# A change to a kernel

A Trainium2 kernel in raw Bass. Each change is traced through the code before it is run; then its result is given, and at the end why.

## The inputs

From the reference program:

~~~python
D_MODEL = 2048
BATCH = 1
SEQ = 256
DEPTH = 1
MLA_HEADS = 8
MLA_Q_RANK = 512
MLA_KV_RANK = 256
MLA_NOPE = 128
MLA_ROPE = 64
MLA_V = 128
ROPE_THETA = 10000.0
Q_BLOCK = 128
GLA_HEADS = 4
GLA_DK = D_MODEL // 2 // GLA_HEADS
GLA_DV = D_MODEL // GLA_HEADS
GLA_GATE_RANK = 16
GLA_TAU = 16.0
GLA_CHUNK = 64
D_FF = 5632
CONV_WIDTH = 3
EPS = 1e-6
IN_SIZES = (MLA_Q_RANK, MLA_KV_RANK, MLA_ROPE,
            GLA_HEADS * GLA_DK, GLA_HEADS * GLA_DK, GLA_HEADS * GLA_DV,
            GLA_GATE_RANK, GLA_HEADS * GLA_DV,
            D_MODEL, D_MODEL)
IN_OFFSETS = tuple(int(v) for v in np.cumsum(IN_SIZES)[:-1])
D_IN = int(sum(IN_SIZES))
kernel_name = 'hybrid_mla_gla_convffn_block'
_drawn_inputs = setup_inputs
def setup_inputs(seed: int = 0) -> dict:
    key = jax.random.key(seed)
    ks = jax.random.split(key, 24)
    def dense(k, shape):
        return jax.random.normal(k, (DEPTH,) + shape, jnp.float32) * (shape[0] ** -0.5)
    def gain(k, n):
        return 1.0 + 0.02 * jax.random.normal(k, (DEPTH, n), jnp.float32)
    def bias(k, n):
        return 0.01 * jax.random.normal(k, (DEPTH, n), jnp.float32)
    return {
        'x': jax.random.normal(ks[0], (BATCH, SEQ, D_MODEL), jnp.float32),
        'c': jax.random.normal(ks[1], (BATCH, D_MODEL), jnp.float32),
        'positions': jnp.broadcast_to(jnp.arange(SEQ, dtype=jnp.int32), (BATCH, SEQ)),
        'w_ada': dense(ks[2], (D_MODEL, 6 * D_MODEL)),
        'b_ada': bias(ks[3], 6 * D_MODEL),
        'g_pre_mix': gain(ks[4], D_MODEL),
        'w_in': dense(ks[5], (D_MODEL, D_IN)),
        'g_q_lat': gain(ks[6], MLA_Q_RANK),
        'w_q_up': dense(ks[7], (MLA_Q_RANK, MLA_HEADS * (MLA_NOPE + MLA_ROPE))),
        'g_kv_lat': gain(ks[8], MLA_KV_RANK),
        'w_kv_up': dense(ks[9], (MLA_KV_RANK, MLA_HEADS * (MLA_NOPE + MLA_V))),
        'w_gla_gate_up': dense(ks[10], (GLA_GATE_RANK, GLA_HEADS * GLA_DK)),
        'b_gla_gate': bias(ks[11], GLA_HEADS * GLA_DK),
        'g_gla_out': gain(ks[12], GLA_DV),
        'w_branch_a': dense(ks[13], (MLA_HEADS * MLA_V, D_MODEL)),
        'w_branch_b': dense(ks[14], (GLA_HEADS * GLA_DV, D_MODEL)),
        'w_mix_out': dense(ks[15], (D_MODEL, D_MODEL)),
        'g_post_mix': gain(ks[16], D_MODEL),
        'g_pre_ffn': gain(ks[17], D_MODEL),
        'w_ffn_up': dense(ks[18], (D_MODEL, 2 * D_FF)),
        'conv_w': jax.random.normal(ks[19], (DEPTH, CONV_WIDTH, 2 * D_FF), jnp.float32) * (CONV_WIDTH ** -0.5),
        'conv_b': bias(ks[20], 2 * D_FF),
        'w_ffn_down': dense(ks[21], (D_FF, D_MODEL)),
        'g_post_ffn': gain(ks[22], D_MODEL),
    }
def setup_inputs(seed=0):
    import zlib
    import numpy as np
    out = dict(_drawn_inputs(seed))
    spreads = {}
    factors = {'g_q_lat': 8.0,
     'g_kv_lat': 8.0,
     'b_gla_gate': 8.0,
     'g_gla_out': 27.17,
     'g_post_mix': 5.118,
     'g_pre_ffn': 13.495,
     'conv_b': 31.135,
     'g_post_ffn': 22.482}
    for name, (base, spread) in spreads.items():
        noise = np.random.default_rng([zlib.crc32(name.encode()), seed]).standard_normal(out[name].shape)
        drawn = base * np.exp(spread * noise) if base else spread * noise
        out[name] = __import__('jax').numpy.asarray(drawn.astype(out[name].dtype))
    for name, factor in factors.items():
        out[name] = (out[name] * factor).astype(out[name].dtype)
    return out
~~~

## The kernel

This version passes the check below. Parts that the changes do not touch are left out, as marked.

~~~python
from contextlib import ExitStack
import numpy as np
import concourse.bass as bass
from concourse import mybir
P = 128
F32 = mybir.dt.float32
F32R = mybir.dt.float32r
I32 = mybir.dt.int32
U8 = mybir.dt.uint8
ALU = mybir.AluOpType
ACT = mybir.ActivationFunctionType
AX = mybir.AxisListType.X
D = 2048
S = 256
NT = S // P
H = 8
NOPE, ROPE, VD = 128, 64, 128
QR, KVR = 512, 256
GH = 4
DK, DV = D // 2 // GH, D // GH
GR = 16
TAU = 16.0
FF = 5632
KT = D // P
EPS = 1e-6
THETA = 10000.0
C_Q = 0
C_KV = C_Q + QR
C_KR = C_KV + KVR
C_GQ = C_KR + ROPE
C_GK = C_GQ + GH * DK
C_GV = C_GK + GH * DK
C_LR = C_GV + GH * DV
C_OG = C_LR + GR
C_GA = C_OG + GH * DV
C_GB = C_GA + D
UC = 512
AC = 1024
RING = 4
ADA_BLOCK = D // P * (D // AC)
MLA_SCALE = float(NOPE + ROPE) ** -0.5
GLA_SCALE = float(DK) ** -0.5
LEVELS = 9
V_BADA, V_C, V_GPRE = 0, 96, 112
V_GQ, V_GKV, V_BGLA, V_GOUT, V_GFFN, V_CB = 128, 132, 134, 142, 146, 162
V_CW = 256
V_END = V_CW + 3 * 2 * FF // P
GROUPS = ([("misc", 8, 4), ("qlat", 8, 4)] + [("gq", 8, 4)] * 2
# ... lines 49 to 52 left out
def starts(name):
    u = t = p = 0
    a = 2 * ADA_BLOCK
    for kind, nu, nt in GROUPS:
        if kind == name:
            return u, t, p, a
        u, t, p = u + nu, t + nt, p + nu // 2 - 1
        if nu in (4, 8) and a < 6 * ADA_BLOCK:
            a += nu // 2
    return u, t, p, a
UNITS = starts("end")[0]
FIRST_OF = {g[0]: starts(g[0]) for g in GROUPS}
def level_masks():
    j, i = np.arange(P)[:, None], np.arange(P)[None, :]
    out = [i == j]
    for lv in range(1, LEVELS - 1):
        h = 1 << (lv - 1)
        out.append((i // (2 * h) == j // (2 * h)) & (j % (2 * h) < h) & (i % (2 * h) >= h))
    return np.concatenate(out, axis=1).astype(np.int32)
def constants():
    ident = np.eye(P, dtype=np.float32)
    rot = np.zeros((P, P), np.float32)
    for b in (0, ROPE):
        for m in range(ROPE // 2):
            rot[b + m + ROPE // 2, b + m] = -1.0
            rot[b + m, b + m + ROPE // 2] = 1.0
    q, k = np.arange(P)[:, None], np.arange(P)[None, :]
    causal = np.where(k <= q, 0.0, -1e30).astype(np.float32)
    inv = 1.0 / (np.float32(THETA) ** (np.arange(0, ROPE, 2, dtype=np.float32) / np.float32(ROPE)))
    inv = np.tile(inv.astype(np.float32), 4)[:, None]
    return np.ascontiguousarray(np.concatenate([ident, rot, causal, inv], axis=1))
def build(nc, ap, out):
# ... lines 85 to 88 left out
    with ctx:
        def sb(name, shape, dt):
            return ctx.enter_context(nc.sbuf_tensor(name, shape, dt))
        def sem(name):
            return ctx.enter_context(nc.semaphore(name))
# ... lines 94 to 100 left out
        ones = sb("ones", [P, P], F32)
        masks = sb("masks", [P, LEVELS - 1, P], U8)
        cos_t = sb("cos_t", [P, S], F32)
        sin_t = sb("sin_t", [P, S], F32)
# ... lines 105 to 112 left out
        def at(kb, name, shape, dt, size_kb):
            words = 1
            for n in shape[1:]:
                words *= n
            assert words * 4 <= size_kb * 1024 and (kb + size_kb) * 1024 <= cap_kb, name
            with nc.sbuf_tensor(name + "_before", [P, max(kb, 0) * 256 + 8], F32):
                with nc.sbuf_tensor(name, shape, dt) as t:
                    pass
            return t
# ... lines 122 to 126 left out
        B = 16
# ... lines 128 to 144 left out
        red = at(B + 37, "red", [P, 2, S], F32, 2)
        masks_i = at(B + 39, "masks_i", [P, LEVELS - 1, P], I32, 4)
        acc_2 = at(B + 128, "acc_2", [P, D], F32, 8)
        lat = at(B + 48, "lat", [P, 6, S], F32, 6)
# ... lines 149 to 163 left out
        w_gate = at(B + 48, "w_gate", [P, GH * DK], F32, 4)
        pre = at(B + 96, "pre", [P, 8, S], F32, 8)
        suf = at(B + 104, "suf", [P, 8, S], F32, 8)
        dec = at(B + 112, "dec", [P, 8, S], F32, 8)
        qk = at(B + 120, "qk", [P, 8, S], F32, 8)
# ... lines 169 to 191 left out
        brow_f = ytmp[:].rearrange("p a t -> p (a t)")
        ps = ctx.enter_context(nc.psum_tensor("ps", [P, 8, UC], F32))
        x_loaded, rows_loaded, const_loaded = sem("x_loaded"), sem("rows_loaded"), sem("const_loaded")
        first_rows_loaded, masks_loaded = sem("first_rows_loaded"), sem("masks_loaded")
        gate_w_loaded, post_loaded, x_again_loaded = sem("gate_w_loaded"), sem("post_loaded"), sem("x_again_loaded")
        post_f_loaded, bias_f_loaded, stored = sem("post_f_loaded"), sem("bias_f_loaded"), sem("stored")
        raw_loaded = [sem(f"raw_loaded{r}") for r in range(RING)]
        ada_loaded = [sem(f"ada_loaded{r}") for r in range(RING)]
        hi_done, lo_done = sem("hi_done"), sem("lo_done")
        pairs_used = sem("pairs_used")
        tile_ready = sem("tile_ready")
        tile_half = sem("tile_half")
        tile_empty = sem("tile_empty")
        ada_used = sem("ada_used")
        acc_zero = sem("acc_zero")
        mod_ready, mod_psum = sem("mod_ready"), sem("mod_psum")
        dve_step, act_step, pool_step = sem("dve_step"), sem("act_step"), sem("pool_step")
        setup_done = sem("setup_done")
        rows_t, vec_ready, c_ready = sem("rows_t"), sem("vec_ready"), sem("c_ready")
        ssq_x, rms_x, norm_x, xt_psum, xt_copied = (sem("ssq_x"), sem("rms_x"), sem("norm_x"), sem("xt_psum"),
                                                    sem("xt_copied"))
        recip_x, attn_zero = sem("recip_x"), sem("attn_zero")
        h_ready, h_hi, h_lo = sem("h_ready"), sem("h_hi"), sem("h_lo")
        angle_ready, table_ready = sem("angle_ready"), sem("table_ready")
        lat_squared, lat_summed, lat_rms, lat_normed, lat_hi, lat_lo = (
            sem("lat_squared"), sem("lat_summed"), sem("lat_rms"), sem("lat_normed"), sem("lat_hi"), sem("lat_lo"))
        rot_ready, rope_done = sem("rot_ready"), sem("rope_done")
        scores_ready, max_ready, exp_done, probs_ready = (sem("scores_ready"), sem("max_ready"), sem("exp_done"),
                                                          sem("probs_ready"))
        pt_ready, pt_copied, ctx_ready, ctx_hi, ctx_lo = (sem("pt_ready"), sem("pt_copied"), sem("ctx_ready"),
                                                          sem("ctx_hi"), sem("ctx_lo"))
        gate_psum, gate_pre, gate_soft, decay_ready = (sem("gate_psum"), sem("gate_pre"), sem("gate_soft"),
                                                       sem("decay_ready"))
        dec_ready, qk_ready, scan_ready, level_ready, level_taken = (
            sem("dec_ready"), sem("qk_ready"), sem("scan_ready"), sem("level_ready"), sem("level_taken"))
        og_psum, og_copied, og_squared, og_summed, og_rms, og_silu, og_gated, og_hi, og_lo = (
            sem("og_psum"), sem("og_copied"), sem("og_squared"), sem("og_summed"), sem("og_rms"), sem("og_silu"),
            sem("og_gated"), sem("og_hi"), sem("og_lo"))
        sig_done, mul_done, merged_ready, merged_hi, merged_lo = (
            sem("sig_done"), sem("mul_done"), sem("merged_ready"), sem("merged_hi"), sem("merged_lo"))
        gate_row, gg_ready = sem("gate_row"), sem("gg_ready")
        rms_y, x1_ready, ssq_1, rms_1, norm_1, x1t_psum, h2_ready, h2_hi, h2_lo = (
            sem("rms_y"), sem("x1_ready"), sem("ssq_1"), sem("rms_1"), sem("norm_1"), sem("x1t_psum"),
# ... lines 235 to 237 left out
        sum_f, rms_f, out_ready = sem("sum_f"), sem("rms_f"), sem("out_ready")
        def halves(t, h):
            v = t[:, :, :].rearrange("p d (b s h) -> p (d b) s h", s=2, h=h)
            return v[:, :, 0, :], v[:, :, 1, :]
        def spread(col, like):
            return col.to_broadcast(list(like.shape))
        class Steps:
            def __init__(self, eng, s):
                self.eng, self.s, self.n = eng, s, 0
            def mark(self, ins):
                ins.then_inc(self.s, 1)
                self.n = self.n + 1
            def wait(self):
                self.eng.wait_ge(self.s, self.n)
        block = ctx.enter_context(nc.Block())
        @block.sync
        def _(sp):
            def load_unit(u, r, src):
                if not isinstance(u, int) or u >= RING:
                    sp.wait_ge(lo_done, u - (RING - 1))
                sp.dma_start(raw[:, r], src).then_inc(raw_loaded[r], 16)
            def load_ada(a, r, src):
                if not isinstance(a, int) or a >= RING:
                    sp.wait_ge(ada_used, a - (RING - 1))
                sp.dma_start(ada[:, r], src).then_inc(ada_loaded[r], 16)
            def two_kt(w, row0, col0):
                return w[bass.ds(row0, 2 * P), bass.ds(col0, UC)].rearrange("(k p) n -> p k n", p=P)
            def ada_src(block_no, kt, half):
                return w_ada[bass.ds(kt * P, P), bass.ds(block_no * D + half * AC, AC)]
            def group(u0, nu, src, a0=None, a_block=None, a_kt=None, slot0=0):
                for j in range(nu):
                    load_unit(u0 + j, (slot0 + j) % RING, src(j))
                    if a0 is not None and j % 2 == 1:
                        n = j // 2
                        load_ada(a0 + n, n % RING, ada_src(a_block, a_kt + n // 2, n % 2))
            def small(dst, src, loaded=rows_loaded):
                sp.dma_start(dst, src).then_inc(loaded, 16)
            def as_rows(v):
                return v.rearrange("(r c) -> r c", c=P)
            def first_ada(half, i):
                for r in range(RING):
                    a = 2 * KT * half + 4 * i + r
                    load_ada(a, r, ada_src(r % 2, 2 * i + r // 2, half))
            def load_misc(j):
                r = j % RING
                rs = w_in[j * 2 * P:(j + 1) * 2 * P, :].rearrange("(k p) n -> p k n", p=P)
                if j >= RING:
                    sp.wait_ge(lo_done, j - (RING - 1))
                sp.dma_start(raw[:, r, :, 0:320], rs[:, :, C_KV:C_KV + 320]).then_inc(raw_loaded[r], 16)
                sp.dma_start(raw[:, r, :, 320:384], rs[:, :, C_KR:C_KR + ROPE]).then_inc(raw_loaded[r], 16)
                sp.dma_start(raw[:, r, :, 384:512], rs[:, :, C_LR:C_LR + P]).then_inc(raw_loaded[r], 16)
# ... lines 289 to 337 left out
            for n in range(4):
# ... lines 339 to 341 left out
                for k in range(2):
                    dst = raw[:, r, k, :].rearrange("p (h e) -> p h e", h=4)
                    sp.dma_start(dst, kvv[:, k, 4 * hh:4 * hh + 4, part * NOPE:part * NOPE + P])\
                        .then_inc(raw_loaded[r], 16)
            s0 = FIRST_OF["gk"][0] % RING
            u0, _, _, a0 = FIRST_OF["gk"]
            with sp.Fori(0, 2) as g:
                group(u0 + 8 * g, 8, lambda j: two_kt(w_in, 256 * j, C_GK + UC * g), a0 + 4 * g, 3, 8 + 2 * g, s0)
            sp.wait_ge(tile_ready, FIRST_OF["gk"][1])
            sp.dma_start(w_gate[0:GR, :], w_gla_gate_up).then_inc(gate_w_loaded, 16)
            u0, _, _, a0 = FIRST_OF["gv"]
            with sp.Fori(0, 2) as g:
                group(u0 + 8 * g, 8, lambda j: two_kt(w_in, 256 * j, C_GV + UC * g), a0 + 4 * g, 3, 12 + 2 * g, s0)
            with sp.Fori(2, 4) as g:
                group(u0 + 8 * g, 8, lambda j: two_kt(w_in, 256 * j, C_GV + UC * g), a0 + 4 * g, 4, 2 * g - 4, s0)
            u0, _, _, a0 = FIRST_OF["og"]
            with sp.Fori(0, 6) as g:
                group(u0 + 8 * g, 8, lambda j: two_kt(w_in, 256 * j, C_OG + UC * g), a0 + 4 * g, 4, 4 + 2 * g, s0)
            with sp.Fori(6, 12) as g:
                group(u0 + 8 * g, 8, lambda j: two_kt(w_in, 256 * j, C_OG + UC * g), a0 + 4 * g, 2, 2 * g - 12, s0)
            sp.wait_ge(og_psum, 8)
            sp.dma_start(gpost_m[:], g_post_mix[0:1, :].to_broadcast([P, D])).then_inc(post_loaded, 16)
            u0, _, _, a0 = FIRST_OF["ba"]
            with sp.Fori(0, 2) as g:
                for n in range(2):
                    group(u0 + 8 * g + 4 * n, 4, lambda j: two_kt(w_branch_a, 256 * j, 2 * UC * g + UC * n),
                          None, None, None, s0)
                    for m in range(2):
                        load_ada(a0 + 4 * g + 2 * n + m, 2 * n + m, ada_src(2, 12 + 2 * g + n, m))
# ... lines 371 to 404 left out
        def _(pe):
            mm = nc.tensor.matmul
            def tile_free(t):
                if not isinstance(t, int) or t >= 4:
                    pe.wait_ge(tile_empty, t - 3)
# ... lines 410 to 430 left out
            def feature_group(u0, t0, nu, moving, slot, kt0=0, moving_ready=None):
                for j in range(0, nu, 2):
                    feature_pair(u0 + j, t0, kt0 + 2 * j, j == nu - 2, moving, (slot + j) % RING, j == 0, moving_ready)
# ... lines 434 to 456 left out
            def mod_columns(n_block, used, bank=4):
                pe.wait_ge(ada_used, used)
                if n_block:
                    pe.wait_ge(mod_ready, n_block)
                for i in range(KT):
                    ins = mm(ps[:, bank, i:i + 1], acc[:, i * P:(i + 1) * P], ones[:, 0:1], start=True, stop=True)
                ins.then_inc(mod_psum, 1)
# ... lines 464 to 528 left out
            def rope_rotate():
                pe.wait_ge(tile_empty, FIRST_OF["kup"][1])
                pe.wait_ge(lat_rms, 1)
                for i in range(4):
                    mm(ps[:, 4 + i // 2, (i % 2) * S:(i % 2 + 1) * S], rot[:], q_rope_in[:, i, :], start=True, stop=True)
                mm(ps[:, 6, 0:S], rot[:], k_rope_in[:], start=True, stop=True).then_inc(rot_ready, 1)
# ... lines 535 to 547 left out
            def transpose_probs(h):
                pe.wait_ge(probs_ready, h + 1)
                if h:
                    pe.wait_ge(pt_copied, h)
                for i in range(3):
                    ins = nc.tensor.transpose(ps[:, 5, i * P:(i + 1) * P], probs[:, h % 3, i * P:(i + 1) * P], ident[:])
                ins.then_inc(pt_ready, 1)
            def context(h):
                pe.wait_ge(pt_copied, h + 1)
                if h:
                    pe.wait_ge(ctx_lo, h)
                else:
                    pe.wait_ge(tile_empty, FIRST_OF["gk"][1])
                hv = slice(h * VD, (h + 1) * VD)
                mm(ps[:, 6, 0:S], v_mla[:, 0, hv], probs_t[:, h % 2, 0:S], start=True, stop=False)
                mm(ps[:, 6, P:S], v_mla[:, 1, hv], probs_t[:, h % 2, S:3 * P], start=False, stop=True)\
                    .then_inc(ctx_ready, 1)
            def mla_at(step):
                h, odd = step // 2, step % 2
                if not odd:
                    if h < H:
                        scores(h)
                    if 0 <= h - 2 < H:
                        context(h - 2)
                elif 0 <= h - 1 < H:
                    transpose_probs(h - 1)
            def gate_preact(n):
                if n == 0:
                    pe.wait_ge(ctx_lo, H)
                    pe.wait_ge(gate_w_loaded, 16)
                else:
                    pe.wait_ge(gate_pre, 4)
                for i in range(4):
                    ft = 4 * n + i
                    ins = mm(ps[:, 6 + i // 2, (i % 2) * S:(i % 2 + 1) * S], w_gate[0:GR, ft * P:(ft + 1) * P],
                             lr_t[0:GR, :], start=True, stop=True)
                ins.then_inc(gate_psum, 1)
            def level(lv):
                pe.wait_ge(qk_ready, lv) if lv else pe.wait_ge(gate_pre, 8)
                if lv:
                    pe.wait_ge(level_taken, lv)
# ... lines 589 to 606 left out
            def gla_out(pr):
                if pr < 2:
                    pe.wait_ge(level_taken, LEVELS)
                    pe.wait_ge(tile_empty, FIRST_OF["og"][1])
                else:
# ... lines 612 to 621 left out
            def gla_norm_sum(hd):
                pe.wait_ge(og_squared, hd + 1)
                for i in range(4):
                    ins = mm(ps[:, 4 + hd // 2, (hd % 2) * S:(hd % 2 + 1) * S], ones[:], o_sq[:, i, :],
                             start=i == 0, stop=i == 3)
                ins.then_inc(og_summed, 1)
# ... lines 628 to 696 left out
            def gate_rows(used, brow):
                pe.wait_ge(ada_used, used)
                for b in range(4):
                    cols = slice(b * UC, (b + 1) * UC)
                    mm(ps[:, 4 + b, :], ones[:], acc[:, cols], start=True, stop=False)
                    row = slice(32 * b, 32 * b + 1)
                    ins = mm(ps[:, 4 + b, :], ones[row, :], brow[row, :], start=False, stop=True)
                ins.then_inc(gate_row, 1)
# ... lines 705 to 727 left out
            with pe.Fori(0, 11) as g:
                for part in range(2):
                    feature_group(u0 + 16 * g + 8 * part, t0 + 8 * g + 4 * part, 8, h2t, s0, moving_ready=h2_lo)
            pe.wait_ge(bias_f_loaded, 16 * 4)
            gate_rows(6 * ADA_BLOCK, brow_f)
            u0, t0, _, _ = FIRST_OF["down"]
            with pe.Fori(0, 2) as g:
                for n in range(2):
                    token_group(u0 + 44 * g + 22 * n, t0 + 4 * g + 2 * n, 22, hid, (s0 + 22 * n) % RING, 2 * n,
                                hid_lo, 1)
        @block.scalar
        def _(act):
            A = nc.scalar.activation
            own = Steps(act, act_step)
            def split(u, slot, loaded, free_sem, free_at):
                act.wait_ge(raw_loaded[slot], loaded)
                if free_sem is not None:
                    act.wait_ge(free_sem, free_at)
                A(w_hi[:, slot], raw[:, slot], ACT.Copy).then_inc(hi_done, 1)
            def loads(u):
                u_q, u_k = FIRST_OF["qup"][0], FIRST_OF["gk"][0]
                return 3 if u < 8 else 2 if u_q <= u < u_k else 1
# ... lines 750 to 752 left out
            def split_at(u0, j, t0, p0, nu=8, nt=4, g=None, per=8):
                u = u0 + 2 + j
                if u >= UNITS:
                    return
                loaded = total[u] if g is None else total[u] + g * (16 * per // RING)
                free = ((pairs_used, p0 + (j - 2) // 2 + 1) if j < nu else (tile_ready, t0 + nt) if j < nu + 2
                        else (pairs_used, p0 + nu // 2))
                split(u, u % RING, loaded, *free)
            def half_tile(t, bank, scale=1.0):
                act.wait_ge(tile_ready, t + 1)
                if not isinstance(t, int) or t >= 2:
                    act.wait_ge(tile_empty, t - 1)
                A(cross[:, bank % 2], ps[:, bank, S:2 * S], ACT.Copy, scale=scale).then_inc(tile_half, 1)
# ... lines 766 to 782 left out
            A(sin_t[:], red[:, 1], ACT.Sin).then_inc(table_ready, 1)
            act.wait_ge(recip_x, 1)
            for t in range(NT):
                A(xn_tok[:, t], x_tok[:, t], ACT.Copy, scale=stat[:, 2 + t:3 + t]).then_inc(norm_x, 1)
# ... lines 787 to 790 left out
            def input_hi(half):
                act.wait_ge(mod_ready, half + 1)
                act.wait_ge(xt_copied, 8)
                for kt in range(8 * half, 8 * half + 8):
                    ins = A(ht[:, kt, 0], xn_t[:, kt], ACT.Identity, bias=mod[:, 0, kt:kt + 1],
                            scale=mod[:, 1, kt:kt + 1])
                    if kt % 4 == 3:
                        ins.then_inc(h_hi, 1)
# ... lines 799 to 804 left out
            def features(u0, t0, p0, nu=8, g=None, per=8, scale=1.0, beside=None, j0=2):
                for j in range(j0, nu):
                    split_at(u0, j, t0, p0, nu, 4, g, per)
                    if beside is not None and j % 2 == 1:
                        beside()
                for f in range(3):
                    half_tile(t0 + f, f, scale)
                split_at(u0, nu, t0, p0, nu, 4, g, per)
                half_tile(t0 + 3, 3, scale)
                split_at(u0, nu + 1, t0, p0, nu, 4, g, per)
                if beside is not None:
                    beside()
# ... lines 817 to 850 left out
            def exps(h):
                act.wait_ge(max_ready, h + 1)
                k = h % 3
                for t in range(NT):
                    part = probs[:, k, t * P:t * P + (t + 1) * P]
                    ins = A(part, part, ACT.Exp, bias=soft[:, k, t:t + 1], scale=MLA_SCALE,
                            accum_out=soft[:, k, 2 + t:3 + t])
                    ins.then_inc(exp_done, 1)
            def copy_probs(h):
                act.wait_ge(pt_ready, h + 1)
                if h >= 2:
                    act.wait_ge(ctx_ready, h - 1)
                A(probs_t[:, h % 2], ps[:, 5, 0:3 * P], ACT.Copy).then_inc(pt_copied, 1)
            def context_hi(h):
                act.wait_ge(ctx_ready, h + 1)
                A(ot[:, h, 0], ps[:, 6, 0:S], ACT.Copy).then_inc(ctx_hi, 1)
            def mla_at(step):
                h, odd = step // 2, step % 2
                if odd:
                    if h < H:
                        exps(h)
                    if 0 <= h - 2 < H:
                        context_hi(h - 2)
                elif 0 <= h - 2 < H:
                    copy_probs(h - 2)
            def log_gate():
                act.wait_ge(gate_pre, 8)
                own.mark(A(dec[:], suf[:], ACT.Abs))
                own.wait()
                own.mark(A(dec[:], dec[:], ACT.Exp, scale=-1.0))
                own.wait()
                A(dec[:], dec[:], ACT.Ln, bias=ones[:, 0:1]).then_inc(gate_soft, 1)
            def decays(lv):
                h = 1 << (lv - 1)
                if lv > 1:
                    act.wait_ge(scan_ready, lv - 1)
                else:
                    act.wait_ge(decay_ready, 1)
                d0, d1 = halves(dec, h)
                A(d1, halves(pre, h)[1], ACT.Exp)
                A(d0, halves(suf, h)[0], ACT.Exp).then_inc(dec_ready, 1)
            def gla_copy(pr):
                act.wait_ge(og_psum, pr + 1)
                A(o_gla[:, 2 * pr:2 * pr + 2, :], ps[:, 6 + pr % 2, :].rearrange("p (k t) -> p k t", k=2), ACT.Copy)\
                    .then_inc(og_copied, 1)
            def gla_square(hd):
                act.wait_ge(og_copied, 2 * hd + 2)
                if hd:
                    act.wait_ge(og_summed, hd)
                A(o_sq[:], o_gla[:, 4 * hd:4 * hd + 4], ACT.Square).then_inc(og_squared, 1)
            steps = [0]
            def beside():
                step = steps[0]
                steps[0] += 1
                mla_at(step)
                if step == 21:
                    log_gate()
                if step % 2 == 1 and 1 <= (step - 21) // 2 <= LEVELS - 1:
                    decays((step - 21) // 2)
                n = step - 40
# ... lines 911 to 1018 left out
                def split_ffn(part, j):
                    split_at(u0 + 8 * part, j, t0 + 8 * g + 4 * part, p0 + 6 * g + 3 * part, 8, 4, g, 16)
                def tap(part, n):
                    ft = part * (FF // P) + 4 * g + n
                    act.wait_ge(tile_empty, t0 + 8 * g + 4 * part + n + 1)
                    dst = conv_a[:, n] if part == 0 else conv_v[:, n]
                    if part == 0 and n == 0:
                        act.wait_ge(hid_ready, 4 * g + 1)
                    A(dst, conv_in[:, n, 2:S + 2], ACT.Identity, bias=vec[:, bass.ds(V_CB + ft, 1)],
                      scale=vec[:, bass.ds(V_CW + 2 * (2 * FF // P) + ft, 1)]).then_inc(conv_first, 1)
                def gelu(n):
                    act.wait_ge(conv_done, 8 * g + n + 2)
                    A(conv_a[:, n], conv_a[:, n], ACT.Gelu_apprx_tanh).then_inc(gelu_done, 1)
                def hidden_hi(n):
                    act.wait_ge(hid_ready, 4 * g + n + 2)
                    A(hid[:, bass.ds(4 * g + n, 1), 0].rearrange("p o t -> p (o t)"), hid_f[:, n % 2], ACT.Copy)\
                        .then_inc(hid_hi, 1)
# ... lines 1036 to 1072 left out
        def _(dve):
            V = nc.vector
            own = Steps(dve, dve_step)
            def chain(ins):
                own.mark(ins)
                own.wait()
            def split(u, slot):
                dve.wait_ge(hi_done, u + 1)
                V.tensor_tensor(w_lo[:, slot], raw[:, slot], w_hi[:, slot].bitcast(F32), ALU.subtract)\
                    .then_inc(lo_done, 1)
            def ada_unit(a, slot, kt, half, loaded, guard=True, dst=acc):
                dve.wait_ge(ada_loaded[slot], loaded)
                if guard:
                    dve.wait_ge(ada_used, a - 1)
                part = dst[:, half * AC:(half + 1) * AC]
                if isinstance(kt, int) and kt == 0:
                    ins = V.tensor_scalar(part, ada[:, slot], c_act[:, 0:1], None, ALU.mult)
                else:
                    ins = V.scalar_tensor_tensor(part, ada[:, slot], c_act[:, bass.ds(kt, 1)], part, ALU.mult, ALU.add)
                ins.then_inc(ada_used, 1)
            def split_at(u0, j, g=None, per=8):
                u = u0 + 2 + j
                if u < UNITS:
                    split(u if g is None else u + per * g, u % RING)
            def ada_at(a, n, kt, g=None, per=8):
                if a is None:
                    return
                av = a + n if g is None else a + n + (per // 2) * g
                loaded = 16 * ((a + n) // RING + 1)
                if g is not None:
                    loaded = loaded + 16 * (per // 2 // RING) * g
                ada_unit(av, (a + n) % RING, kt + n // 2, n % 2, loaded)
            def inner(u0, nu, a=None, kt=None, g=None, per=8, beside=None, j0=2):
                for j in range(j0, nu):
                    split_at(u0, j, g, per)
                    if j % 2 == 1:
                        ada_at(a, j // 2 - 1, kt, g, per)
                        if beside is not None:
                            beside()
            def features(u0, t0, nu, dst, a=None, kt=None, g=None, per=8, scale=None, beside=None,
                         j0=2):
                inner(u0, nu, a, kt, g, per, beside, j0)
                for f in range(4):
                    if f == 3:
                        split_at(u0, nu, g, per)
                    sum_tile(t0 + f, f, dst(f), scale)
                split_at(u0, nu + 1, g, per)
                ada_at(a, nu // 2 - 1, kt, g, per)
                if beside is not None:
                    beside()
            def sum_tile(t, bank, dst, scale=None):
                dve.wait_ge(tile_half, t + 1)
                if scale is None:
                    ins = V.tensor_tensor(dst, ps[:, bank, 0:S], cross[:, bank % 2], ALU.add)
                else:
                    ins = V.scalar_tensor_tensor(dst, ps[:, bank, 0:S], scale, cross[:, bank % 2], ALU.mult, ALU.add)
                ins.then_inc(tile_empty, 1)
# ... lines 1130 to 1140 left out
            for part in (-0.0019350051879882812, -3.019916050561733e-07):
                chain(V.scalar_tensor_tensor(red[:], turn[:], part, red[:], ALU.mult, ALU.add))
            chain(V.tensor_scalar(red[:, 0], red[:, 0], float(np.pi / 2), None, ALU.add))
            V.tensor_scalar(red[:], red[:], 3.1415925, -3.1415925, ALU.min, ALU.max).then_inc(angle_ready, 1)
            dve.wait_ge(c_ready, 1)
            def take_mod(n, dst, base, bank=4):
                dve.wait_ge(mod_psum, n + 1)
                return V.tensor_tensor(mod[:, dst], ps[:, bank, 0:KT], vec[:, base:base + KT], ALU.add)
            def one_plus_times(dst, gain):
                return V.scalar_tensor_tensor(mod[:, dst], mod[:, dst], 1.0, vec[:, gain:gain + KT], ALU.add, ALU.mult)
            def first_ada(half, i, r):
                a = ADA_BLOCK * half + 4 * i + r
                ada_unit(a, r, 2 * i + r // 2, half, 16 * (8 * half + i + 1), not isinstance(a, int) or a >= 2,
                         (acc, acc_2)[r % 2])
            def take_first_mod(half):
                dve.wait_ge(mod_psum, half + 1)
                k0 = 8 * half
                for n in range(2):
                    own.mark(V.tensor_tensor(mod[:, n, k0:k0 + 8], ps[:, 4, 8 * n:8 * n + 8],
                                             vec[:, V_BADA + n * KT + k0:V_BADA + n * KT + k0 + 8], ALU.add))
                own.wait()
                V.scalar_tensor_tensor(mod[:, 1, k0:k0 + 8], mod[:, 1, k0:k0 + 8], 1.0,
                                       vec[:, V_GPRE + k0:V_GPRE + k0 + 8], ALU.add, ALU.mult).then_inc(mod_ready, 1)
                dve.wait_ge(mod_ready, half + 1)
            def input_f(q):
                for kt in range(4 * q, 4 * q + 4):
                    ins = V.tensor_scalar(h_f[:, kt], xn_t[:, kt], mod[:, 1, kt:kt + 1], mod[:, 0, kt:kt + 1],
                                          ALU.mult, ALU.add)
                ins.then_inc(h_ready, 1)
            def input_lo(q):
                dve.wait_ge(h_hi, q + 1)
                dve.wait_ge(h_ready, q + 1)
                ks = slice(4 * q, 4 * q + 4)
                V.tensor_tensor(ht[:, ks, 1], h_f[:, ks], ht[:, ks, 0].bitcast(F32), ALU.subtract).then_inc(h_lo, 1)
# ... lines 1175 to 1177 left out
            dve.wait_ge(rms_x, 1)
            V.reciprocal(stat[:, 2:4], stat[:, 2:4]).then_inc(recip_x, 1)
            dve.wait_ge(masks_loaded, 16)
            V.tensor_copy(masks[:], masks_i[:])
# ... lines 1182 to 1208 left out
            def latents_at(step):
                if step == 0:
                    dve.wait_ge(lat_rms, 1)
                    chain(V.reciprocal(lat_r[:], lat_r[:]))
                if step == 1:
                    for i in range(6):
# ... lines 1215 to 1246 left out
            for i in range(4):
                V.tensor_tensor(rope_tmp[:, i % 2], ps[:, 4 + i // 2, (i % 2) * S:(i % 2 + 1) * S], sin_t[:], ALU.mult)
                chain(V.tensor_tensor(q_rope[:, i], q_rope_in[:, i], cos_t[:], ALU.mult))
                V.tensor_tensor(q_rope[:, i], q_rope[:, i], rope_tmp[:, i % 2], ALU.add).then_inc(rope_done, 1)
            V.tensor_tensor(rope_tmp[:, 0], ps[:, 6, 0:S], sin_t[:], ALU.mult)
            chain(V.tensor_tensor(k_rope[:], k_rope_in[:], cos_t[:], ALU.mult))
            V.tensor_tensor(k_rope[:], k_rope[:], rope_tmp[:, 0], ALU.add).then_inc(rope_done, 1)
            def mask_and_max(h):
                dve.wait_ge(scores_ready, h + 1)
# ... lines 1256 to 1258 left out
                def diagonal(v):
                    return v.rearrange("p (a b) -> p a b", b=2 * P)[:, :, 0:P]
                V.tensor_copy(probs[:, k, P:2 * P], ps[:, 4, P:2 * P])
                bias = causal[:].rearrange("p (o n) -> p o n", o=1).to_broadcast([P, 2, P])
                chain(V.tensor_tensor(diagonal(probs[:, k]), diagonal(ps[:, 4]), bias, ALU.add))
                V.tensor_reduce(soft[:, k, 0:1], probs[:, k, 0:P], AX, ALU.max)
                chain(V.tensor_reduce(soft[:, k, 1:2], probs[:, k, P:3 * P], AX, ALU.max))
                V.tensor_scalar(soft[:, k, 0:2], soft[:, k, 0:2], -MLA_SCALE, None, ALU.mult).then_inc(max_ready, 1)
            def normalise(h):
                dve.wait_ge(exp_done, 2 * h + 2)
                k = h % 3
                chain(V.reciprocal(soft[:, k, 4:6], soft[:, k, 2:4]))
                V.tensor_scalar(probs[:, k, 0:P], probs[:, k, 0:P], soft[:, k, 4:5], None, ALU.mult)
                V.tensor_scalar(probs[:, k, P:3 * P], probs[:, k, P:3 * P], soft[:, k, 5:6], None, ALU.mult)\
                    .then_inc(probs_ready, 1)
            def context_lo(h):
                dve.wait_ge(ctx_hi, h + 1)
                V.tensor_tensor(ot[:, h, 1], ps[:, 6, 0:S], ot[:, h, 0].bitcast(F32), ALU.subtract).then_inc(ctx_lo, 1)
            def mla_at(step):
                h, odd = step // 2, step % 2
                if odd:
                    if h < H:
                        mask_and_max(h)
                    if 0 <= h - 2 < H:
                        context_lo(h - 2)
                elif 0 <= h - 1 < H:
                    normalise(h - 1)
            def gate_bias(n):
                dve.wait_ge(gate_psum, n + 1)
                for i in range(4):
                    ft = 4 * n + i
                    V.tensor_scalar(suf[:, ft], ps[:, 6 + i // 2, (i % 2) * S:(i % 2 + 1) * S],
                                    vec[:, V_BGLA + ft:V_BGLA + ft + 1], None, ALU.add).then_inc(gate_pre, 1)
            def log_decay():
                dve.wait_ge(gate_soft, 1)
                chain(V.scalar_tensor_tensor(pre[:], suf[:], 0.0, dec[:], ALU.min, ALU.subtract))
                V.tensor_scalar(pre[:], pre[:], 1.0 / TAU, None, ALU.mult)
                V.memset(suf[:], 0.0).then_inc(decay_ready, 1)
                dve.wait_ge(decay_ready, 1)
            def products(lv):
                h = 1 << (lv - 1)
                dve.wait_ge(dec_ready, lv)
                dve.wait_ge(level_ready, lv)
                V.tensor_tensor(halves(qk, h)[1], halves(q_gla, h)[1], halves(dec, h)[1], ALU.mult)
                V.tensor_tensor(halves(qk, h)[0], halves(k_gla, h)[0], halves(dec, h)[0], ALU.mult).then_inc(qk_ready, 1)
            def scan(lv):
                h = 1 << (lv - 1)
                p0, p1 = halves(pre, h)
                s0_, _ = halves(suf, h)
                chain(V.tensor_tensor(s0_, s0_, spread(p1[:, :, h - 1:h], s0_), ALU.add))
                V.tensor_tensor(p1, p1, spread(p0[:, :, h - 1:h], p1), ALU.add).then_inc(scan_ready, 1)
                dve.wait_ge(scan_ready, lv)
            def select(lv):
                dve.wait_ge(level_ready, lv + 1)
                def by_head(b, n=P):
                    return ps[:, b, 0:GH * n].rearrange("p (h n) -> p h n", h=GH)
                if lv == 0:
                    dve.wait_ge(attn_zero, 2)
                    m = masks[:, 0:1, :].to_broadcast([P, GH, P])
                    V.copy_predicated(attn0[:, :, 0:P], m, by_head(6))
                    V.copy_predicated(attn1[:], m, by_head(7)).then_inc(level_taken, 1)
                elif lv < LEVELS - 1:
                    h = 1 << (lv - 1)
                    def second(v):
                        return v.rearrange("p (b s h) -> p b s h", s=2, h=h)[:, :, 1]
                    m = second(masks[:, lv])
                    for b, dst in ((6, attn0[:, :, 0:P]), (7, attn1)):
                        for hd in range(GH):
                            src = ps[:, b, hd * P // 2:(hd + 1) * P // 2].rearrange("p (b h) -> p b h", h=h)
                            ins = V.copy_predicated(second(dst[:, hd]), m, src)
                    ins.then_inc(level_taken, 1)
                else:
                    V.tensor_copy(attn0[:, :, P:S], by_head(6)).then_inc(level_taken, 1)
                dve.wait_ge(level_taken, lv + 1)
# ... lines 1333 to 1338 left out
                    own.wait()
                    part = o_gla[:, 4 * i:4 * i + 4]
                    own.mark(V.tensor_tensor(part, part, o_r[:, i:i + 1].to_broadcast([P, 4, S]), ALU.mult))
                else:
                    own.wait()
                    dve.wait_ge(og_silu, 1)
                    part, gate = (b[:].rearrange("p (h i) t -> p h i t", i=4)[:, :, i] for b in (o_gla, og))
                    V.scalar_tensor_tensor(part, part, vec[:, V_GOUT + i:V_GOUT + i + 1], gate, ALU.mult, ALU.mult)\
                        .then_inc(og_gated, 1)
            steps = [0]
            def beside():
                step = steps[0]
                steps[0] += 1
                mla_at(step)
                if step in (20, 21):
                    gate_bias(step - 20)
                if step == 22:
                    log_decay()
                if step % 2 == 0 and 1 <= (step - 22) // 2 <= LEVELS - 1:
                    lv = (step - 22) // 2
                    products(lv)
                    if lv < LEVELS - 1:
                        scan(lv)
                if step % 2 == 1 and 0 <= (step - 25) // 2 <= LEVELS - 1:
                    select((step - 25) // 2)
                if 52 <= step < 64:
                    gla_norm(step - 52)
            def column(buf, n):
                return buf[:, bass.ds(n, 1)].rearrange("p o t -> p (o t)")
            beside()
            u0, t0, _, a0 = FIRST_OF["gk"]
            for g in range(2):
                features(u0 + 8 * g, t0 + 4 * g, 8, lambda f: k_gla[:, 4 * g + f], a0 + 4 * g, 8 + 2 * g, beside=beside)
            u0, t0, _, a0 = FIRST_OF["gv"]
            for g in range(4):
                if g == 2:
                    take_mod(2, 3, V_BADA + 3 * KT).then_inc(mod_ready, 1)
                kt = 12 + 2 * g if g < 2 else 2 * g - 4
                inner(u0 + 8 * g, 8, a0 + 4 * g, kt, beside=beside)
                for t in range(NT):
                    n = t0 + 2 * g + t
                    if t == 1:
                        for j in (8, 9):
                            split_at(u0 + 8 * g, j)
# ... lines 1383 to 1390 left out
            for g in range(4):
                if g == 2:
                    chain(take_mod(3, 4, V_BADA + 4 * KT, 6))
                    one_plus_times(4, V_GFFN).then_inc(mod_ready, 1)
                kt = 12 + 2 * g if g < 2 else 2 * g - 4
# ... lines 1396 to 1425 left out
            def gate_gain(n, dst, gpost):
                dve.wait_ge(gate_row, n + 1)
                for b in range(4):
                    cols = slice(b * UC, (b + 1) * UC)
                    ins = V.tensor_tensor(dst[:, cols], ps[:, 4 + b, :], gpost[:, cols], ALU.mult)
                ins.then_inc(gg_ready, 1)
# ... lines 1432 to 1438 left out
            with dve.Fori(0, 4) as g:
                own.n = n0 + 4 * g
                inner(u0, 8, a0, 2 * g, g)
                for f in range(7):
                    if f == 3:
                        split_at(u0, 8, g)
                    if f < 4:
                        sum_tile(t0 + 4 * g + f, f, ytmp[:, f % 2])
                        dve.wait_ge(tile_empty, t0 + 4 * g + f + 1)
                        y, gb = ytmp[:, f % 2], column(gate_b, 4 * g + f)
                        chain(V.tensor_tensor(y, y, gb, ALU.mult))
                        V.tensor_tensor(gb, y, column(gate_a, 4 * g + f), ALU.add).then_inc(merged_ready, 1)
                    if f == 3:
                        split_at(u0, 9, g)
# ... lines 1453 to 1460 left out
            with dve.Fori(0, 2) as g:
                for n in range(2):
                    a, kt = a0 + 4 * n, 8 + 4 * g + 2 * n
                    inner(u0 + 8 * n, 8, a, kt, g, 16)
                    for t in range(NT):
# ... lines 1466 to 1472 left out
                        V.tensor_tensor(x1[:, t, cols], ps[:, bank, :], gg_m[:, cols], ALU.mult).then_inc(tile_empty, 1)
            V.tensor_reduce(stat[:, 16:18], stat[:, 8:16].rearrange("p (t n) -> p t n", t=2), AX, ALU.add)\
                .then_inc(sum_f, 1)
            dve.wait_ge(rms_y, 1)
            chain(V.reciprocal(stat[:, 18:20], stat[:, 18:20]))
            dve.wait_ge(x_again_loaded, 16)
            dve.wait_ge(tile_empty, FIRST_OF["ffn"][1])
            for t in range(NT):
                V.scalar_tensor_tensor(x1[:, t], x1[:, t], stat[:, 18 + t:19 + t], x_again[:, t], ALU.mult, ALU.add)\
                    .then_inc(x1_ready, 1)
            dve.wait_ge(x1_ready, 2)
            dve.wait_ge(rms_1, 1)
            chain(V.reciprocal(stat[:, 6:8], stat[:, 6:8]))
            for t in range(NT):
                V.tensor_scalar(xn1[:, t], x1[:, t], stat[:, 6 + t:7 + t], None, ALU.mult).then_inc(norm_1, 1)
            for b in range(1, 8, 2):
                dve.wait_ge(x1t_psum, b + 1)
                for k in range(2):
                    kt = 2 * b + k
                    ins = V.tensor_scalar(h2_f[:, kt], ps[:, b, k * S:(k + 1) * S], mod[:, 4, kt:kt + 1],
                                          mod[:, 3, kt:kt + 1], ALU.mult, ALU.add)
                ins.then_inc(h2_ready, 1)
                for q in {1: (), 3: (0,), 5: (1,), 7: (2, 3)}[b]:
# ... lines 1496 to 1499 left out
            dve.wait_ge(ada_used, 6 * ADA_BLOCK)
            chain(V.memset(conv_in[:, :, 0:2], 0.0))
            for n, s in enumerate((conv_done, hid_ready, hid_lo)):
                V.memset(hid_f[:, 0, n:n + 1], 0.0).then_inc(s, 1)
# ... lines 1504 to 1508 left out
            with dve.Fori(0, FF // UC) as g:
                own.n = n0 + 8 * g
                def sum_conv(part, f):
                    if part or f == 0:
                        dve.wait_ge(conv_done, 8 * g + (f + 2 if part else 1))
                    sum_tile(t0 + 8 * g + 4 * part + f, f, conv_in[:, f, 2:S + 2])
                def taps(part, n):
                    ft = part * (FF // P) + 4 * g + n
                    dve.wait_ge(conv_first, 8 * g + 4 * part + n + 1)
                    dst = conv_a[:, n] if part == 0 else conv_v[:, n]
                    chain(V.scalar_tensor_tensor(dst, conv_in[:, n, 1:S + 1],
                                                 vec[:, bass.ds(V_CW + 2 * FF // P + ft, 1)], dst,
                                                 ALU.mult, ALU.add))
                    V.scalar_tensor_tensor(dst, conv_in[:, n, 0:S], vec[:, bass.ds(V_CW + ft, 1)], dst,
                                           ALU.mult, ALU.add).then_inc(conv_done, 1)
                def hidden(n):
                    dve.wait_ge(gelu_done, 4 * g + n + 1)
                    dve.wait_ge(hid_lo, 4 * g + max(n, 1))
                    dve.wait_ge(conv_done, 8 * g + 4 + n + 2)
                    V.tensor_tensor(hid_f[:, n % 2], conv_a[:, n], conv_v[:, n], ALU.mult).then_inc(hid_ready, 1)
                def hidden_lo(n):
                    dve.wait_ge(hid_hi, 4 * g + n + 1)
                    V.tensor_tensor(column(hid[:, :, 1], 4 * g + n), hid_f[:, n % 2],
                                    column(hid[:, :, 0], 4 * g + n).bitcast(F32), ALU.subtract).then_inc(hid_lo, 1)
# ... lines 1533 to 1560 left out
            for g in range(2):
                for n in range(2):
# ... lines 1563 to 1568 left out
                    for t in range(NT):
# ... lines 1570 to 1573 left out
                        dve.wait_ge(tile_half, t0 + 4 * g + bank + 1)
                        cols = slice((2 * g + n) * UC, (2 * g + n + 1) * UC)
                        V.tensor_tensor(f_tok[:, t, cols], ps[:, bank, :], gg_f[:, cols], ALU.mult)\
                            .then_inc(tile_empty, 1)
            V.tensor_reduce(stat[:, 20:22], stat[:, 8:16].rearrange("p (t n) -> p t n", t=2), AX, ALU.add)\
                .then_inc(sum_f, 1)
            dve.wait_ge(rms_f, 1)
            chain(V.reciprocal(stat[:, 22:24], stat[:, 22:24]))
            dve.wait_ge(tile_empty, FIRST_OF["down"][1] + 8)
            for n in range(4):
                t, c0 = n // 2, (n % 2) * (D // 2)
                part = f_tok[:, t, c0:c0 + D // 2]
                V.scalar_tensor_tensor(part, part, stat[:, 22 + t:23 + t], x1[:, t, c0:c0 + D // 2], ALU.mult, ALU.add)\
                    .then_inc(out_ready, 1)
        @block.gpsimd
        def _(pool):
            nc.gpsimd.memset(eps_t[:], EPS).then_inc(setup_done, 1)
            nc.gpsimd.memset(ones[:], 1.0).then_inc(setup_done, 1)
            pool.wait_ge(gate_psum, 1)
            nc.gpsimd.memset(attn0[:], 0.0).then_inc(attn_zero, 1)
            nc.gpsimd.memset(attn1[:], 0.0).then_inc(attn_zero, 1)
def kernel(**inputs):
    import concourse.bacc as bacc
    from concourse.bass_utils import run_bass_kernel_spmd
    names = ["x", "c", "positions", "w_ada", "b_ada", "g_pre_mix", "w_in", "g_q_lat", "w_q_up", "g_kv_lat",
             "w_kv_up", "w_gla_gate_up", "b_gla_gate", "g_gla_out", "w_branch_a", "w_branch_b", "w_mix_out",
             "g_post_mix", "g_pre_ffn", "w_ffn_up", "conv_w", "conv_b", "w_ffn_down", "g_post_ffn"]
    nc = bacc.Bacc("TRN2", target_bir_lowering=False, num_devices=1, dynamic_dma_scratch_size=1024)
    arrays = {f"in_{n}": np.ascontiguousarray(inputs[n]) for n in names}
    arrays["in_constants"] = constants()
    arrays["in_masks"] = level_masks()
    args = []
    for n, a in arrays.items():
        t = nc.dram_tensor(n, a.shape, mybir.dt.from_np(a.dtype), kind="ExternalInput").ap()
        args.append(t[0] if n[3:].startswith("w_") else t)
    out = nc.dram_tensor("out", (1, S, D), F32, kind="ExternalOutput").ap()
    build(nc, args, out)
    r = run_bass_kernel_spmd(nc, [arrays], core_ids=[0])
    return r.results[0]["out"]
~~~

## The check

Each version is built for the chip and then run in the instruction-level simulator with its race detector on. The run must end, and the outputs must be finite and agree with the reference within bounds. A version can fail by a data race, a semaphore race, a deadlock, NaN or inf, wrong values, a read of memory that it has not written, or a refusal by the build. The simulator fills memory that was never written with NaN and refuses most reads of bytes that still belong to an earlier tile.

## Change 1, to the kernel above

~~~diff
--- before.py
+++ after.py
@@ -210,7 +210,7 @@
         rows_t, vec_ready, c_ready = sem("rows_t"), sem("vec_ready"), sem("c_ready")
         ssq_x, rms_x, norm_x, xt_psum, xt_copied = (sem("ssq_x"), sem("rms_x"), sem("norm_x"), sem("xt_psum"),
                                                     sem("xt_copied"))
-        recip_x, attn_zero = sem("recip_x"), sem("attn_zero")
+        recip_x, attn_zero, suffix_ready = sem("recip_x"), sem("attn_zero"), sem("suffix_ready")
         h_ready, h_hi, h_lo = sem("h_ready"), sem("h_hi"), sem("h_lo")
         angle_ready, table_ready = sem("angle_ready"), sem("table_ready")
         lat_squared, lat_summed, lat_rms, lat_normed, lat_hi, lat_lo = (
@@ -884,6 +884,7 @@
                 h = 1 << (lv - 1)
                 if lv > 1:
                     act.wait_ge(scan_ready, lv - 1)
+                    act.wait_ge(qk_ready, lv - 1)
                 else:
                     act.wait_ge(decay_ready, 1)
                 d0, d1 = halves(dec, h)
@@ -1301,13 +1302,6 @@
                 dve.wait_ge(level_ready, lv)
                 V.tensor_tensor(halves(qk, h)[1], halves(q_gla, h)[1], halves(dec, h)[1], ALU.mult)
                 V.tensor_tensor(halves(qk, h)[0], halves(k_gla, h)[0], halves(dec, h)[0], ALU.mult).then_inc(qk_ready, 1)
-            def scan(lv):
-                h = 1 << (lv - 1)
-                p0, p1 = halves(pre, h)
-                s0_, _ = halves(suf, h)
-                chain(V.tensor_tensor(s0_, s0_, spread(p1[:, :, h - 1:h], s0_), ALU.add))
-                V.tensor_tensor(p1, p1, spread(p0[:, :, h - 1:h], p1), ALU.add).then_inc(scan_ready, 1)
-                dve.wait_ge(scan_ready, lv)
             def select(lv):
                 dve.wait_ge(level_ready, lv + 1)
                 def by_head(b, n=P):
@@ -1357,8 +1351,6 @@
                 if step % 2 == 0 and 1 <= (step - 22) // 2 <= LEVELS - 1:
                     lv = (step - 22) // 2
                     products(lv)
-                    if lv < LEVELS - 1:
-                        scan(lv)
                 if step % 2 == 1 and 0 <= (step - 25) // 2 <= LEVELS - 1:
                     select((step - 25) // 2)
                 if 52 <= step < 64:
@@ -1592,6 +1584,15 @@
             pool.wait_ge(gate_psum, 1)
             nc.gpsimd.memset(attn0[:], 0.0).then_inc(attn_zero, 1)
             nc.gpsimd.memset(attn1[:], 0.0).then_inc(attn_zero, 1)
+            for lv in range(1, LEVELS - 1):
+                h = 1 << (lv - 1)
+                p0, p1 = halves(pre, h)
+                s0, _ = halves(suf, h)
+                pool.wait_ge(dec_ready, lv)
+                nc.gpsimd.tensor_tensor(s0, s0, spread(p1[:, :, h - 1:h], s0), ALU.add).then_inc(suffix_ready, 1)
+                pool.wait_ge(suffix_ready, lv)
+                nc.gpsimd.tensor_tensor(p1, p1, spread(p0[:, :, h - 1:h], p1), ALU.add).then_inc(scan_ready, 1)
+                pool.wait_ge(scan_ready, lv)
 def kernel(**inputs):
     import concourse.bacc as bacc
     from concourse.bass_utils import run_bass_kernel_spmd
~~~

### Trace

1. The hunks, in order.
   - Hunk 1 adds a semaphore, `suffix_ready`.
   - Hunk 2 makes ACT's `decays(lv)` wait for `qk_ready` >= lv-1 as well, when lv > 1.
   - Hunk 3 removes DVE's `scan(lv)`: two adds on `suf` and `pre`, one `chain`, the `scan_ready` increment and a DVE wait for it.
   - Hunk 4 removes its call inside `beside`.
   - Hunk 5 puts the same two adds on Pool for lv 1..7, with waits for `dec_ready`, `suffix_ready` and `scan_ready`.

2. Semaphore and names. The printed `sem(...)` calls come to about a hundred, far from the 256 that the Trainium skill's overview gives per core. `halves` and `spread` are defined in `build` before the block, so the Pool function sees them. `s0` there is local. No SBUF is added.

3. Hunk 2: does `dec` stay protected? `decays(lv)` overwrites all of `dec`, and `products(lv-1)` on DVE reads it. Before, `scan_ready` came from DVE after the products; now it comes from Pool, whose loop, apart from its own two semaphores, waits only on `dec_ready` and may run ahead of the products.
   - lv = 1: ACT waits `decay_ready` >= 1, after `log_decay` has read `dec`.
   - lv = 2: ACT waits `scan_ready` >= 1 and `qk_ready` >= 1. The second product of level 1 carries `.then_inc(qk_ready, 1)`.
   - lv = 8: `qk_ready` >= 7, the second product of level 7.
   
   The first product, which reads half 1 of `dec`, has no increment. The VectorE page states strict FIFO with a pipeline flush after each op, so the next op starts only after the previous one has drained; that read is over when the second product completes. PE's wait on `qk_ready` for both halves of `qk` uses the same order. The line that replaces DVE's program order is `act.wait_ge(qk_ready, lv - 1)`.

4. Does that added wait close a cycle? `products(lv-1)` waits `dec_ready` >= lv-1 and `level_ready` >= lv-1. The former comes from `decays(lv-1)`, earlier on ACT. In the old code `decays(lv)` waited for a `scan_ready` issued on DVE after `products(lv-1)`, so it already depended on everything those products need. By step number, `products(1)` is at DVE step 24 and `decays(2)` at ACT step 25; `products(7)` is at 36 and `decays(8)` at 37. Part of `level` is left out, but no dependency of ACT on PE is added beyond the old one. Apart from its own two semaphores, Pool's loop needs only `dec_ready` lv, which needs `scan_ready` lv-1, from its own previous trip. The chain descends in lv and has no cycle.

5. Hunk 3: what else did the removed DVE waits hold up? They ordered the `scan` adds among themselves and before the next DVE work. `products(lv+1)` touches `qk`, `q_gla`, `k_gla` and `dec`, with its own waits on `dec_ready` and `level_ready`; `select` touches `ps`, masks and attention tiles. Neither printed body reads `pre` or `suf`. The `chain` call also bumped `own.n`, and the increment vanishes with the instruction, so count and semaphore remain equal: seven fewer of each. Later code does `own.n = n0 + 4 * g`; the line that sets `n0` is left out, so nothing is claimed from it.

6. Hunk 5, level 1. h = 1. `halves(pre, 1)` has shape [128, 1024, 1]: 8 tiles times 128 pairs. Merging d with b is regular, since 256 = 128 * 2. `p1[:, :, 0:1]` is spread to the same shape. All operands are fp32 in SBUF, none in PSUM, which GPSIMD may not touch. The GPSIMD page describes a `TENSOR_TENSOR` add there, so engine and memory are legal.
   Pool waits `dec_ready` >= 1. ACT's two Exp instructions read `pre` half 1 and then `suf` half 0; the increment is on the second. The skill gives ACT as strict FIFO, and DVE's product already reads the first Exp's output after this same wait. The initial writes of `pre` and `suf` in `log_decay` reach Pool through `decay_ready`, then ACT, then `dec_ready`.

7. Order between the two Pool adds. The first writes `suf` half 0 and reads the last column of `p1`. The second writes `p1` and reads the last column of `p0`. `pool.wait_ge(suffix_ready, lv)` stands between them, closing the write-after-read on `p1`. Each add is in place with an identical pattern for its first input; the spread source of the second add is in half 0, disjoint from its output. The spread source of the first is another tensor.
   Could a Q7 core lag? The GPSIMD page warns about core-to-core staleness, but each add is within partitions and semaphore waits separate them all. After the second, `pool.wait_ge(scan_ready, lv)` covers the next trip, which reads `suf` and `pre` under a different halving.

8. Middle and last trips. lv = 4: h = 8, [128, 128, 8], the spread column is 7:8; waits are `dec_ready` 4, `suffix_ready` 4, `scan_ready` 4. lv = 7: h = 64, [128, 16, 64], column 63:64. `range(1, 8)` matches the old `lv < LEVELS - 1`. `decays(8)` then reads with h = 128 after `scan_ready` >= 7. `scan_ready` has one printed incrementer, Pool; seven increments, each in order by the self-wait. `suffix_ready` likewise.

9. Could Pool overrun ACT? Scan 2 needs `dec_ready` >= 2, so `decays(2)` has read the results of scan 1 first. The first add's result is also finished when `scan_ready` rises, because of the `suffix_ready` wait. No reader is skipped.

10. Reuse of `pre` (B+96) and `suf` (B+104) later: would a later owner previously ordered by DVE now miss Pool? The last Pool write precedes `scan_ready` 7, then `decays(8)`, `dec_ready` 8 and `products(8)`. A later owner already had to come after the reads in `decays(8)`, so Pool's accesses precede it too.

11. Pool's position. The two memsets come before the loop, gated by `gate_psum` >= 1, which is met before `gate_pre` reaches 8 and hence before `log_gate`. `select(0)` needs `attn_zero` >= 2, issued before any scan wait. Nothing stalls.

12. Weighing. The arithmetic and level sequence are unchanged and only the engine moves. The riskiest new access is ACT overwriting `dec` while the level's products may still read it, now that Pool can finish first; `act.wait_ge(qk_ready, lv - 1)` closes that. What remains open is only the omitted code. The forecast is a pass.

Verdict before the run: it passes the check (chance of passing: 93 in 100).

### Result

The version passed the check.

## Why change 1 passed

A near version failed with a data race:

~~~text
RaceCondition: Single-core race (core 0)
WRITE(dec) without proper synchronization with prior op READ(dec) which is DVE instruction #402, but this WRITE is only synchronized with DVE instructions through #400.
Prior Instruction I-9190 : DVE TensorTensor wait:S[level_ready]>=1 out=[dt.float32@qk_set+1:[[2048, 128], [2, 1024]]] in=[dt.float32@q_gla_set+1:[[2048, 128], [2, 1024]], dt.float32@dec_set+1:[[2048, 128], [2, 1024]]] op=AluOpType.mult 
Current Instruction I-6936 : ACT Activation wait:S[scan_ready]>=1 out=[dt.float32@dec_set+2:[[2048, 128], [4, 512], [1, 2]]] in=[dt.float32@pre_set+2:[[2048, 128], [4, 512], [1, 2]], 0, 1, 0] func=ActivationFunctionType.Exp 
~~~

From that version to this one:

~~~diff
--- before.py
+++ after.py
@@ -885,4 +885,5 @@
                 if lv > 1:
                     act.wait_ge(scan_ready, lv - 1)
+                    act.wait_ge(qk_ready, lv - 1)
                 else:
                     act.wait_ge(decay_ready, 1)
~~~

Moving the scan to Pool breaks an order that came free before. In the kernel before the change DVE ran `products(lv)` and then `scan(lv)`, so a `scan_ready` increment from DVE also meant that the products had finished reading `dec`. Apart from its own two semaphores, Pool's loop waits only for `dec_ready`, so its `scan_ready` says nothing about DVE's reads, while `decays(lv)` overwrites all of `dec`.

The line that keeps this right is `act.wait_ge(qk_ready, lv - 1)`: the second product of the level before carries the `qk_ready` increment, and it follows the first on DVE's in-order queue.

The near version lacks exactly that line. Its message names the pair: the ACT Exp, waiting on `scan_ready` >= 1, writes `dec_set+2`, and DVE instruction #402, a multiply of `q_gla_set+1` by `dec_set+1`, reads `dec`; the write is synchronized with DVE only through #400. That is the first product of level 1 against the first Exp of `decays(2)`.

The deciding rule is from the code and the message: a semaphore raised by Pool after a wait on ACT does not order ACT behind DVE's reads. Pool's own adds are kept in turn by the `suffix_ready` and `scan_ready` waits. A chip run of either version: not run.

The trace in hindsight. The forecast was right. Step 3 decided it: it named the overwrite of `dec` and the added `qk_ready` wait, and the near version fails there. Step 2's count holds: the printed `sem(...)` calls, with both four-entry rings and `suffix_ready`, come to 100, below 256. One support in step 3 is false as worded: the VectorE page does not state strict FIFO, which stands on other pages of the Trainium skill, and it says that a next op that is not held starts before the earlier one has drained. What the step needs is only DVE's in-order queue, and the check accepted that order. Step 4 partly rested on the left-out body of `level`, and step 5 left `n0` open; the pass settles both for the simulator, along with the Pool operands of step 6.

To carry over. When work that raises a semaphore moves to another engine, list what each waiter of that semaphore also gained from the old engine's program order, here DVE's reads of `dec`, and check that a wait replaces it.
